# Three-layer transformer stack: three attention types, MLPs and a gated output

A Trainium2 kernel in Tile, and a series of changes to it. Each change is traced through the code, then its result is given.

The kernel keeps the activations in `x` as eight planes of 128 partitions by 256 tokens and runs three attention blocks, each followed by an MLP, then a gated output stage. Weights come from DRAM as chunks in the fixed list `order`; `W.pump` splits each chunk into high and low parts, and each `W.take()` hands out the next one. The Tensor engine multiplies into eight PSUM banks that `Banks` lends out, and the Vector and Scalar engines evacuate them. `Fill` holds generators whose steps are issued between attention units so that the Tensor engine has other matmuls to run. Tile derives the waits from the order in which the code issues accesses to each tile, so a matmul gets the right weights only if the calls to `W.take()` follow `order`.

## The inputs

The reference program's inputs, by name, type and shape:

~~~text
x: float32 [1, 256, 1024]
a_w_in: float32 [1, 1024, 3088]
a_w_gk2: float32 [1, 16, 512]
a_b_gk: float32 [1, 512]
a_onorm: float32 [1, 256]
a_w_out: float32 [1, 1024, 1024]
kv_norm: float32 [1024]
w_kv: float32 [1024, 256]
b_w_q: float32 [1, 1024, 1024]
b_sinks: float32 [1, 16]
b_w_out: float32 [1, 1024, 1024]
rel_table: float32 [32, 16]
ln_mix: float32 [2, 1024]
ln_mlp: float32 [2, 1024]
w_up: float32 [2, 1024, 4096]
w_down: float32 [2, 4096, 1024]
ln_final: float32 [1024]
p_2: float32 [1, 1, 256, 256]
norm_mix_g_2: float32 [1, 1024]
w_in_2: float32 [1, 1024, 5888]
b_gate_2: float32 [1, 2048]
q_norm_g_2: float32 [1, 128]
k_norm_g_2: float32 [1, 128]
rel_bias_2: float32 [32, 12]
w_out_a_2: float32 [1, 1024, 1024]
w_out_b_2: float32 [1, 256, 1024]
w_out_2: float32 [1, 1024, 1024]
norm_mlp_g_2: float32 [1, 1024]
w_ff1_2: float32 [1, 1024, 4096]
w_ff2_2: float32 [1, 4096, 1024]
norm_ple_g_2: float32 [1, 1024]
w_ple_gate_2: float32 [1, 1024, 1024]
w_ple_2: float32 [1, 256, 1024]
final_norm_g_2: float32 [1024]
~~~

## The kernel

This version passes the check below. Parts that the changes do not touch are left out, as marked.

~~~python
import math
from contextlib import ExitStack
import numpy as np
import concourse.bass as bass
import concourse.tile as tile
from concourse import mybir
from concourse._compat import with_exitstack
F32 = mybir.dt.float32
F32R = mybir.dt.float32r
U8 = mybir.dt.uint8
AF = mybir.ActivationFunctionType
ALU = mybir.AluOpType
AX = mybir.AxisListType
PSUM = bass.MemoryType.PSUM
DRAM = bass.MemoryType.DRAM
P = 128
T = 256
NK = 8
CH = 2048
EPS = 1e-6
NEG = -1e30
G_KV, G_MIX0, G_MIX1, G_MLP0, G_MLP1, G_FIN, G_MIX2, G_MLP2, G_PLE, G_OUT = range(10)
C_ONORM, C_BGK, C_BGATE, C_END = 80, 82, 86, 102
# ... lines 24 to 28 left out
class Weights:
    RAW, BUFS = 3, 4
# ... lines 31 to 36 left out
    def load_to(self, j):
        while self.n_load <= min(j, len(self.chunks) - 1):
            i = self.n_load
            t = self.raw.tile([P, CH], F32, tag="raw", name=f"raw{i}")
            if i == 0:
                for q in range(2):
                    sl = slice(q * CH // 2, (q + 1) * CH // 2)
                    self.nc.sync.dma_start(t[:, sl], self.chunks[i][:, sl])
            else:
                self.nc.sync.dma_start(t, self.chunks[i])
            self.loaded[i] = t
            self.n_load += 1
    def pump(self, n=1):
        nc = self.nc
        for _ in range(n):
            i = self.n_split
            if self.part is None:
                if i >= len(self.chunks) or i - min(self.live | {self.cur}) >= self.BUFS:
                    return
                if i - self.cur >= self.ahead:
                    return
                self.load_to(i)
                h = self.hi.tile([P, CH], F32R, tag="wh", name=f"wh{i}")
                l = self.lo.tile([P, CH], F32R, tag="wl", name=f"wl{i}")
                self.part = (h, l, self.loaded.pop(i), 0)
            h, l, t, q = self.part
            sl = slice(q * CH // 2, (q + 1) * CH // 2)
            nc.scalar.copy(h[:, sl], t[:, sl])
            nc.vector.tensor_tensor(l[:, sl], t[:, sl], h[:, sl].bitcast(F32), ALU.subtract)
            self.part = (h, l, t, 1)
            if q == 1:
                self.split[i] = (h, l)
                self.part = None
                self.n_split += 1
                self.load_to(self.n_split + self.RAW - 1)
    def take(self):
        i = self.cur
        while self.n_split <= i:
            self.pump()
        self.cur += 1
        self.live.add(i)
        return self.split.pop(i) + (i,)
    def done(self, w):
        self.live.remove(w[2])
class Banks:
    def __init__(self, pool):
        self.pool, self.idle, self.used = pool, list(range(8)), []
    def get(self, name):
        i = self.idle.pop(0)
        t = self.pool.tile([P, 512], F32, tag=f"b{i}", name=name)
        self.used.append((t, i))
        return t
    def done(self, *tiles):
        for t in tiles:
            j = next(j for j, u in enumerate(self.used) if u[0] is t)
            self.idle.append(self.used.pop(j)[1])
class Fill:
    def __init__(self, *gens):
        self.gens = list(gens)
    def add(self, *gens):
        self.gens.extend(gens)
    def run(self, n=None):
        while self.gens and n != 0:
            try:
                next(self.gens[0])
                n = None if n is None else n - 1
            except StopIteration:
                self.gens.pop(0)
@with_exitstack
def stack_kernel(ctx: ExitStack, tc: tile.TileContext, a, out):
    nc = tc.nc
    mm = nc.tensor.matmul
    cpool = ctx.enter_context(tc.tile_pool(name="consts", bufs=1))
    xpool = ctx.enter_context(tc.tile_pool(name="xg", bufs=1))
    npool = ctx.enter_context(tc.tile_pool(name="norm", bufs=2))
    wraw = ctx.enter_context(tc.tile_pool(name="wraw", bufs=Weights.RAW))
    whi = ctx.enter_context(tc.tile_pool(name="whi", bufs=Weights.BUFS))
    wlo = ctx.enter_context(tc.tile_pool(name="wlo", bufs=Weights.BUFS))
    B = Banks(ctx.enter_context(tc.tile_pool(name="ps", bufs=1, space=PSUM)))
    dpool = ctx.enter_context(tc.tile_pool(name="dram", bufs=1, space=DRAM))
    order = []
    def add(name, idx=None):
        ap = a[name]
        for i in range(ap.shape[0]) if idx is None else idx:
            order.append(ap[i])
    add("w_qk"), add("w_v"), add("w_gate"), add("w_oa")
    add("w_up0"), add("w_dn0")
    add("w_q1", [0, 1]), add("w_kv"), add("w_q1", [2, 3])
    add("w_o1k"), add("w_o1")
    add("w_up1"), add("w_dn1")
    add("w2_kava"), add("w2_qa"), add("w2_qb"), add("w2_kb"), add("w2_vb"), add("w2_vb2"), add("w2_g")
    add("w2_oa", [0, 1, 2]), add("w2_ob"), add("w2_oa", [3]), add("w2_o")
    add("w2_up"), add("w2_dn")
    add("w2_pg", [0, 1]), add("w2_ple"), add("w2_pg", [2, 3])
    W = Weights(tc, wraw, whi, wlo, order)
    x = cpool.tile([P, NK, T], F32, name="x")
    gains = cpool.tile([P, C_END], F32, name="gains")
    wglr = cpool.tile([P, NK, 16], F32, name="wglr")
    ident = cpool.tile([P, P], F32, name="ident")
    sinks = cpool.tile([P, 16], F32, name="sinks")
    ones = cpool.tile([P, 1], F32, name="ones")
    nc.vector.memset(ones, 1.0)
    nc.scalar.dma_start(gains, a["gains"])
    nc.scalar.dma_start(wglr, a["w_glr"])
    warm = cpool.tile([P, 1], F32, name="warm")
    nc.scalar.copy(warm, ones)
    for i in range(4):
        nc.sync.dma_start(x[:, 2 * i : 2 * i + 2, :], a["xT"][:, 2 * i : 2 * i + 2, :])
    W.load_to(0)
    nc.sync.dma_start(ident, a["ident"])
    W.load_to(2)
    nhalf = cpool.tile([P, 16], F32, name="nhalf")
    nc.vector.memset(nhalf, -0.5)
    def gcol(which, k):
        return gains[:, which * 8 + k : which * 8 + k + 1]
    def two(ps):
        return ps.rearrange("p (o t) -> p o t", o=2)
    def flat(t):
        return t.rearrange("p a b -> p (a b)")
    def twice(rb):
        return rb.unsqueeze(1).to_broadcast([P, 2, T])
    def new_x():
        xh = xpool.tile([P, NK, T], F32R, tag="xh", name="xh")
        xl = xpool.tile([P, NK, T], F32R, tag="xl", name="xl")
        return xh, xl
# ... lines 162 to 167 left out
    def square_into(acc, k, src, scale=1.0, first=0, eng=nc.gpsimd):
        if k == first:
            nc.scalar.activation(acc, src, AF.Square, scale=scale)
        else:
            sq = npool.tile([P, T], F32, tag="sq", name="sq")
            nc.scalar.activation(sq, src, AF.Square, scale=scale)
            eng.tensor_tensor(acc, acc, sq, ALU.add)
    def new_acc(tag="acc"):
        return npool.tile([P, T], F32, tag=tag, name=tag)
# ... lines 177 to 183 left out
    def rsqrt_small(src, n, scale, name):
        ms = npool.tile([P, 16], F32, tag="ms", name=name + "_ms")
        r = npool.tile([P, 16], F32, tag="rn", name=name + "_r", bufs=3)
# ... lines 187 to 198 left out
    def norm_bcast(r, name):
        ps = B.get(name + "_pb")
        bcast_cols(ps, r, 2)
        rb = npool.tile([P, T], F32, tag="rb", name=name + "_rb")
# ... lines 203 to 210 left out
    def tileA(w, i):
        return w[0][:, i * P : (i + 1) * P], w[1][:, i * P : (i + 1) * P]
    def colx(xs, k):
        return xs[0][:, k, :], xs[1][:, k, :]
    def pair_part(ps, w, xs, o, ks, nk=NK, i0=0):
        for k in ks:
            mmA(
                ps[:, o * T : (o + 1) * T], tileA(w, i0 + o * nk + k), colx(xs, k),
                first=(o == 0 and k == 0), last=(k == nk - 1),
            )
    def pair(xs, name, evac, own=False):
        w = W.take()
        ps = B.get(name)
        pair_part(ps, w, xs, 0, range(NK))
        W.pump()
        yield
        pair_part(ps, w, xs, 1, range(NK))
        W.done(w)
        evac(ps)
        if not own:
            B.done(ps)
        W.pump(2)
        yield
    def late_two(xs, name, late=6, mid=None):
        ws, pss = [], []
        for i in range(2):
            ws.append(W.take())
            pss.append(B.get(f"{name}{i}"))
            for o in range(2):
                pair_part(pss[i], ws[i], xs, o, range(late))
                W.pump()
        for o in range(2):
            pair_part(pss[0], ws[0], xs, o, range(late, NK))
        W.done(ws[0])
        r = mid() if mid else None
        for o in range(2):
            pair_part(pss[1], ws[1], xs, o, range(late, NK))
        W.done(ws[1])
        W.pump(2)
        return pss[0], pss[1], r
# ... lines 251 to 258 left out
    def halves(xs, t):
        return lambda k: tuple(z[:, k, t * P : (t + 1) * P] for z in xs)
    def parities(xs, t):
        return lambda k: tuple(z[:, k, :].rearrange("p (i r) -> p r i", r=2)[:, t, :] for z in xs)
    def groupB(xs, cols, name, evac, n=512):
        ps2 = [B.get(f"{name}_t{t}") for t in range(2)]
# ... lines 265 to 277 left out
        def __init__(self, gain, more=None):
            self.xs, self.acc, self.gain, self.more, self.late = new_x(), new_acc(), gain, more, []
# ... lines 280 to 294 left out
    def residual(ps, p, nxt, more=False):
        sl = slice(2 * p, 2 * p + 2)
        nc.vector.tensor_tensor(x[:, sl, :], x[:, sl, :], two(ps), ALU.add)
        B.done(ps)
        nxt.finish()
        nxt.start(2 * p, 2 * p + 1)
        if not more:
            nxt.finish()
    def next_x(g):
        return Next(lambda k: gcol(g, k))
    g0 = ExitStack()
    gp = g0.enter_context(tc.tile_pool(name="gla", bufs=1, reuse_waits="tile"))
    dsw = dpool.tile([16, 384], F32, name="dsw")
    dbb = dpool.tile([4, 2, 4, 256], F32, name="dbb")
    xs = new_x()
    acc = new_acc()
    wgh = gp.tile([P, NK, 16], F32R, name="wgh")
    wgl = gp.tile([P, NK, 16], F32R, name="wgl")
    for k in range(NK):
        split_x(xs, k, gcol(G_MIX0, k))
        if k == 1:
            nc.scalar.copy(wgh, wglr)
# ... lines 317 to 324 left out
    reset = gp.tile([P, 16, 64], F32, tag="v", name="reset")
    nc.gpsimd.memset(reset, 1.0)
    nc.gpsimd.memset(reset[:, :, 0:1], 0.0)
    attnT = gp.tile([P, 2, 4, P], F32, name="attnT")
# ... lines 329 to 346 left out
    wgk2 = gp.tile([16, 512], F32, name="wgk2")
    nc.gpsimd.dma_start(wgk2, a["w_gk2"])
    glr = gp.tile([16, T], F32, name="glr")
    nc.vector.tensor_tensor(glr, ps_glr[:16, :T], rb[:16], ALU.mult)
    B.done(ps_glr)
    q_s = gp.tile([P, 4, T], F32, tag="q", name="q_s")
    k_s = gp.tile([P, 4, T], F32, tag="k", name="k_s")
# ... lines 354 to 363 left out
    maskf = gp.tile([P, P], F32, tag="sg", name="maskf", bufs=2)
    nc.gpsimd.dma_start(maskf, a["maskg"])
    maskg = gp.tile([P, P], U8, name="maskg")
    nc.gpsimd.tensor_copy(maskg, maskf)
    tabs = gp.tile([32, 28], F32, tag="tabs", name="tabs")
    nc.gpsimd.dma_start(tabs, a["tabs"])
    oh = gp.tile([32, 1664], F32, tag="og_h", name="oh")
    nc.gpsimd.dma_start(oh, a["oh"])
    neg = gp.tile([16, 1664], F32, tag="og_l", name="neg")
    nc.gpsimd.dma_start(neg, a["neg"].partition_broadcast(16))
    def biases():
        bb = gp.tile([16, 1664], F32, tag="os", name="bb")
# ... lines 376 to 391 left out
    ga = gp.tile([P, 4, T], F32, tag="ga", name="ga")
    gm = gp.tile([P, 4, T], F32, tag="gm", name="gm")
# ... lines 394 to 405 left out
    bc = gp.tile([P, 16, 64], F32, tag="bc", name="bc")
    E1 = gp.tile([P, 4, T], F32, tag="E1", name="E1")
    E2 = gp.tile([P, 4, T], F32, tag="E2", name="E2")
    E3 = gp.tile([P, 16, 64], F32, tag="E3", name="E3")
    dl = gp.tile([P, 4, 4], F32, name="dl")
    E3h = E3.rearrange("p (h c) i -> p h (c i)", h=4)
    def gla_k(p):
        return lambda ps: nc.vector.tensor_tensor(k_s[:, 2 * p : 2 * p + 2, :], two(ps), rb2, ALU.mult)
    def gla_v(cg):
        def evac(t, ps):
            nc.scalar.activation(v[:, t, cg * 512 : (cg + 1) * 512], ps, AF.Copy, scale=r_nat[:, t : t + 1])
        return evac
    gate = gp.tile([P, 8, T], F32, tag="gate", name="gate")
    def gla_gate(p):
        def evac(ps):
            gg = gate[:, 2 * p : 2 * p + 2, :]
            nc.vector.tensor_tensor(gg, two(ps), rb2, ALU.mult)
            sg = gp.tile([P, 2, T], F32, tag="sg", name=f"sg{p}", bufs=2)
# ... lines 424 to 426 left out
    F = Fill(
# ... lines 428 to 436 left out
    v = gp.tile([P, 2, 1024], F32, tag="v", name="v")
# ... lines 438 to 449 left out
    for t in range(2):
        ps = B.get(f"sc{t}")
        ts_ = slice(t * P, (t + 1) * P)
        for h in range(4):
            mm(ps[:, h * P : (h + 1) * P], E2[:, h, ts_], q_s[:, h, ts_], start=True, stop=True)
# ... lines 455 to 461 left out
    kdn = gp.tile([P, 2, 4, P], F32, tag="k", name="kdn")
# ... lines 463 to 470 left out
    S = [gp.tile([P, 4, T], F32, tag=tg, name=f"S{c}") for c, tg in enumerate(("ga", "gm", "bc"))]
# ... lines 472 to 497 left out
    o_s = gp.tile([P, 4, 2, T], F32, tag="os", name="o_s")
    sqs = [gp.tile([P, 2, 2, T], F32, tag=f"E{hp + 1}", name=f"sqs{hp}") for hp in range(2)]
    og = (gp.tile([P, 8, T], F32R, tag="og_h", name="og_h"), gp.tile([P, 8, T], F32R, tag="og_l", name="og_l"))
    def gla_out(h):
        ps = B.get(f"o{h}")
        for vt in range(2):
            vc = slice(h * T + vt * P, h * T + vt * P + P)
            for t in range(2):
                mm(
                    ps[:, vt * T + t * P : vt * T + (t + 1) * P], v[:, t, vc], attnT[:, t, h, :],
                    start=(vt == 0 and t == 0), stop=False, skip_group_check=True,
                )
            for c in range(1, 4):
# ... lines 511 to 518 left out
        B.done(ps)
    def gla_stats(hp):
        ps = B.get(f"ost{hp}")
        for o in range(2):
            for t in range(2):
                c = 2 * o + t
                mm(ps[:, c : c + 1], sqs[hp][:, o, 0, t * P : (t + 1) * P], ones, start=True, stop=True)
        r = rsqrt_small(ps[:, 0:4], 4, 1.0 / 256, f"on{hp}")
        B.done(ps)
        return r
    def gla_norm(hp, r_o):
        ps = B.get(f"orb{hp}")
        bcast_cols(ps, r_o, 4)
        for o in range(2):
            h = 2 * hp + o
            for vt in range(2):
                nc.vector.scalar_tensor_tensor(
                    o_s[:, h, vt], o_s[:, h, vt], gains[:, C_ONORM + vt : C_ONORM + vt + 1],
                    ps[:, o * T : (o + 1) * T], ALU.mult, ALU.mult,
                )
            nc.scalar.copy(og[0][:, 2 * h : 2 * h + 2, :], o_s[:, h])
        for o in range(2):
            h = 2 * hp + o
            sl = slice(2 * h, 2 * h + 2)
            nc.vector.tensor_tensor(og[1][:, sl, :], o_s[:, h], og[0][:, sl, :].bitcast(F32), ALU.subtract)
        B.done(ps)
    gla_out(0), gla_out(1)
    F.run(1)
    r01 = gla_stats(0)
    F.run(1)
    gla_out(2)
    gla_norm(0, r01)
    F.run(2)
    gla_out(3)
    nxt = next_x(G_MLP0)
    accs = [B.get(f"oa{p}") for p in range(4)]
    for c in range(4):
        w = W.take()
        if c < 3:
            for kk in range(2):
                k = 2 * c + kk
                for o in range(8):
                    mmA(
                        accs[o // 2][:, (o % 2) * T : (o % 2 + 1) * T], tileA(w, kk * 8 + o), colx(og, k),
                        first=(k == 0 and o % 2 == 0), last=False,
                    )
                    if o == 3 and k == 1:
                        r23 = gla_stats(1)
                    if o == 3 and k == 2:
                        gla_norm(1, r23)
                W.pump(2)
            W.done(w)
        else:
            for p in range(4):
                for o in range(2 * p, 2 * p + 2):
                    for kk in range(2):
                        mmA(
                            accs[p][:, (o % 2) * T : (o % 2 + 1) * T], tileA(w, kk * 8 + o), colx(og, 6 + kk),
                            first=False, last=(kk == 1),
                        )
                residual(accs[p], p, nxt, more=(p < 3))
            W.done(w)
            W.pump(2)
    xs, acc = nxt.xs, nxt.acc
    g0.close()
    def mlp(xs, acc, nxt_of, name):
        with tc.tile_pool(name=name, bufs=1, reuse_waits="tile") as mp:
            uh = mp.tile([P, 32, T], F32R, name="uh")
            ul = mp.tile([P, 32, T], F32R, name="ul")
            def evac(p, rb, pump=True):
                def go(ps):
                    t = mp.tile([P, 2, T], F32, tag="t", name=f"t{p}", bufs=2)
                    s = mp.tile([P, 2, T], F32, tag="s", name=f"s{p}", bufs=2)
                    nc.vector.scalar_tensor_tensor(t, two(ps), 0.0, twice(rb), ALU.max, ALU.mult)
                    if pump:
                        W.pump()
                    sl = slice(2 * p, 2 * p + 2)
                    nc.scalar.activation(s, t, AF.Square)
                    nc.scalar.copy(uh[:, sl, :], s)
                    nc.vector.tensor_tensor(ul[:, sl, :], s, uh[:, sl, :].bitcast(F32), ALU.subtract)
                return go
            p0, p1, r = late_two(xs, name + "u", mid=lambda: norm_stats(name, acc))
            keep = []
            def hold(ps):
                keep.append(ps)
# ... lines 604 to 615 left out
            B.done(p2)
            Fill(*[pair(xs, f"{name}u{p}", evac(p, rb)) for p in range(3, 16)]).run()
            nxt = nxt_of()
            for o in range(8):
                ps = B.get(f"{name}d{o}")
                for kh in range(2):
                    w = W.take()
                    for k in range(16):
                        mmA(
                            ps[:, :T], tileA(w, k), (uh[:, kh * 16 + k, :], ul[:, kh * 16 + k, :]),
                            first=(kh == 0 and k == 0), last=(kh == 1 and k == 15),
                        )
                        if k == 7:
# ... lines 629 to 636 left out
        return nxt.xs, nxt.acc
    xs, acc = mlp(xs, acc, lambda: next_x(G_MIX1), "m0")
    s1 = ExitStack()
    sp = s1.enter_context(tc.tile_pool(name="swa", bufs=1, reuse_waits="tile"))
    biasS = sp.tile([P, 16, T], F32, name="biasS")
# ... lines 642 to 646 left out
    xk = (sp.tile([P, NK, T], F32R, name="xkh"), sp.tile([P, NK, T], F32R, name="xkl"))
    for k in range(NK):
        split_x(xk, k, gcol(G_KV, k))
    p0, p1, r_nat = late_two(xs, "q1", late=7, mid=lambda: norm_stats("n1", acc))
    w = W.take()
    ps_kv = B.get("kv")
# ... lines 653 to 666 left out
    qT = sp.tile([P, 8, 2, P], F32, name="qT")
    def q_evac(p):
        def go(ps):
            nc.vector.scalar_tensor_tensor(
                rev(qT[:, 2 * p : 2 * p + 2]), ps.rearrange("p (o t i) -> p o t i", o=2, t=2), 0.125,
                rb.rearrange("p (t i) -> p t i", t=2).unsqueeze(1).to_broadcast([P, 2, 2, P]), ALU.mult, ALU.mult,
            )
        return go
    q_evac(0)(p0)
    kT2 = sp.tile([P, 2, T], F32, name="kT2")
# ... lines 677 to 682 left out
    vs = sp.tile([P, 2, 2, 65], F32, name="vs")
# ... lines 684 to 692 left out
    oT = (sp.tile([P, 8, T], F32R, name="oT_h"), sp.tile([P, 8, T], F32R, name="oT_l"))
    s_of, st_of, pt_of, ot_of = {}, {}, {}, {}
    def swa_scores(f):
        s = s_of[f] = sp.tile([P, 2, 384], F32, tag="s", name=f"s{f}", bufs=3)
        st = st_of[f] = sp.tile([P, 16], F32, tag="st", name=f"st{f}", bufs=4)
        kv = f // 4
        for j in range(2):
            h, p0 = 2 * f + j, 64 * j
            ps = B.get(f"S{f}{j}")
            mm(ps[:, 0:P], qT[p0 : p0 + 64, f, 0, :], kT2[p0 : p0 + 64, kv, 0:P], start=True, stop=True)
            mm(ps[:, P:384], qT[p0 : p0 + 64, f, 1, :], kT2[p0 : p0 + 64, kv, :], start=True, stop=True)
            for n, (lo, hi, b) in enumerate(((0, P, biasS[:, h, P:T]), (P, 384, biasS[:, h, :]))):
                nc.vector.tensor_tensor_reduce(
                    s[:, j, lo:hi], ps[:, lo:hi], b, 1.0, sinks[:, h : h + 1], ALU.add, ALU.max,
                    st[:, 2 * j + n : 2 * j + n + 1],
                )
            B.done(ps)
        nc.vector.tensor_scalar(st[:, 4:8], st[:, 0:4], -1.0, None, ALU.mult)
        nc.vector.tensor_tensor(
            st[:, 12:16].rearrange("p (j n) -> p j n", j=2), st[:, 4:8].rearrange("p (j n) -> p j n", j=2),
            sinks[:, 2 * f : 2 * f + 2].unsqueeze(2).to_broadcast([P, 2, 2]), ALU.add,
        )
        for j in range(2):
            for n, (lo, hi) in enumerate(((0, P), (P, 384))):
                c = 2 * j + n
                nc.scalar.activation(s[:, j, lo:hi], s[:, j, lo:hi], AF.Exp, bias=st[:, 4 + c : 5 + c])
        nc.scalar.activation(st[:, 12:16], st[:, 12:16], AF.Exp)
    def swa_T(f):
        s, st = s_of.pop(f), st_of[f]
        pt = pt_of[f] = sp.tile([P, 2, 3, P], F32, tag="pt", name=f"pt{f}", bufs=2)
        for j in range(2):
            ps = B.get(f"T{f}{j}")
            for b in range(3):
                nc.tensor.transpose(ps[:, b * P : (b + 1) * P], s[:, j, b * P : (b + 1) * P], ident)
            nc.scalar.copy(pt[:, j], ps[:, :384].rearrange("p (b i) -> p b i", b=3))
            B.done(ps)
    def swa_values(f):
        kv, pt, st = f // 4, pt_of.pop(f), st_of.pop(f)
        ps = B.get(f"O{f}")
        vv = [vs[:, t, kv, :] for t in range(2)]
        po = ps[:, :260].rearrange("p (j t d) -> p j t d", j=2, t=2)
        for j in range(2):
            mm(po[:, j, 0, :], pt[:, j, 0, :], vv[0], start=True, stop=True)
            mm(po[:, j, 1, :], pt[:, j, 1, :], vv[0], start=True, stop=False)
            mm(po[:, j, 1, :], pt[:, j, 2, :], vv[1], start=False, stop=True)
        rs_ = st[:, 8:12].rearrange("p (j t) -> p j t", j=2)
        nc.vector.tensor_tensor(rs_, po[:, :, :, 64], st[:, 12:16].rearrange("p (j t) -> p j t", j=2), ALU.add)
        nc.vector.reciprocal(rs_, rs_)
        ot = ot_of[f] = sp.tile([P, 2, 2, 64], F32, tag="ot", name=f"ot{f}", bufs=2)
        nc.vector.tensor_tensor(
            ot.rearrange("p t j d -> p j t d"), po[:, :, :, 0:64],
            rs_.unsqueeze(3).to_broadcast([P, 2, 2, 64]), ALU.mult,
        )
        B.done(ps)
    def swa_oT(f):
        ot = ot_of.pop(f)
        ps = B.get(f"OT{f}")
        for t in range(2):
            nc.tensor.transpose(ps[:, t * P : (t + 1) * P], ot[:, t].rearrange("p j d -> p (j d)"), ident)
        src = rev(ps[:, :T].rearrange("p (t i) -> p t i", t=2))
        oh = oT[0][:, f, :].rearrange("p (t i) -> p t i", t=2)
        ol = oT[1][:, f, :].rearrange("p (t i) -> p t i", t=2)
        nc.scalar.copy(oh, src)
        nc.vector.tensor_tensor(ol, src, oh.bitcast(F32), ALU.subtract)
        B.done(ps)
    okw = {}
    def swa_out(f, accs):
        if f % 4 == 0:
            okw[0] = W.take()
        for o in range(4):
            mmA(
                accs[o // 2][:, (o % 2) * T : (o % 2 + 1) * T], tileA(okw[0], (f % 4) * 4 + o), colx(oT, f),
                first=(f == 0 and o % 2 == 0), last=(f == 7),
            )
        if f % 4 == 3:
            W.done(okw[0])
    W.ahead = 2
    F = Fill(pair(xs, "q12", q_evac(2)), pair(xs, "q13", q_evac(3)))
    F.run(1)
    swa_scores(0)
    F.run(1)
    swa_scores(1)
    F.run(1)
    swa_T(0)
    accs = None
    for f in range(8):
        F.run(1)
        if f == 5:
            W.ahead = W.BUFS
        if f >= 3:
            accs = accs or [B.get(f"o1k{p}") for p in range(2)]
            swa_out(f - 3, accs)
        if f + 1 < 8:
            swa_T(f + 1)
        if f + 2 < 8:
            swa_scores(f + 2)
        swa_values(f)
        if f >= 1:
            swa_oT(f - 1)
        if f < 7:
            W.pump()
    swa_out(5, accs)
    nxt = next_x(G_MLP1)
    swa_oT(7)
    swa_out(6, accs)
    W.pump()
    w0 = W.take()
    p0 = B.get("o12")
    for o in range(2):
        pair_part(p0, w0, oT, o, range(7))
    swa_out(7, accs)
    for p in range(2):
        residual(accs[p], p, nxt, more=(p == 0))
    for o in range(2):
        pair_part(p0, w0, oT, o, [7])
    residual(p0, 2, nxt)
    W.done(w0)
    w0 = W.take()
    p1 = B.get("o13")
    for o in range(2):
        pair_part(p1, w0, oT, o, range(8))
        W.pump()
    W.done(w0)
    residual(p1, 3, nxt)
    W.pump(2)
    xs, acc = nxt.xs, nxt.acc
    s1.close()
    g12 = cpool.tile([P, 8], F32, name="g12")
    nc.vector.tensor_tensor(g12, gains[:, 8 * G_FIN : 8 * G_FIN + 8], gains[:, 8 * G_MIX2 : 8 * G_MIX2 + 8], ALU.mult)
    acc2 = new_acc("acc2")
    def next_two():
        return Next(
            lambda k: g12[:, k : k + 1], lambda k: square_into(acc2, k, x[:, k, :], scale=gcol(G_FIN, k))
        )
    xs, acc = mlp(xs, acc, next_two, "m1")
    g2 = ExitStack()
    bp = g2.enter_context(tc.tile_pool(name="mix2", bufs=1, reuse_waits="tile"))
    tabs2 = bp.tile([P, 16, T], F32, tag="gz", name="tabs2").rearrange("p a b -> p (a b)")
# ... lines 831 to 841 left out
    zqk = [bp.tile([P, 10, P], F32, tag=f"oa{t}", name=f"zqk{t}") for t in range(2)]
    va = bp.tile([P, 2, T], F32, tag="va", name="va")
# ... lines 844 to 866 left out
    tmp = npool.tile([P, 16], F32, tag="tmp", name="n2_t")
# ... lines 868 to 871 left out
    rn = cpool.tile([P, 4], F32, name="rn")
# ... lines 873 to 881 left out
    rb1 = npool.tile([P, T], F32, tag="rb1", name="rb1", bufs=1)
    nc.scalar.copy(rb1, psb[:, :T])
    rb = npool.tile([P, T], F32, tag="rb", name="rb_2")
    nc.scalar.copy(rb, psb[:, T:])
    B.done(psb)
    rb2 = twice(rb)
    def heads(ps):
        return ps.rearrange("p (h d) -> p h d", d=P)
    def scaled(dst, src, t):
        nc.scalar.activation(dst, src, AF.Copy, scale=rn[:, 2 + t : 3 + t])
# ... lines 892 to 896 left out
    qaT = bp.tile([P, 8, T], F32, tag="qaT", name="qaT")
    kaT = bp.tile([P, 2, T], F32, tag="kaT", name="kaT")
    rq = bp.tile([P, 2, 8], F32, name="rq")
    CA = 128.0**-0.5
    def rope_token_half(t):
        z = zqk[t]
        w1 = bp.tile([P, 10, P], F32, tag="kbT", name=f"rp1{t}")
        w2 = bp.tile([P, 10, P], F32, tag="vb", name=f"rp2{t}")
        ss = bp.tile([P, 16], F32, tag="rss", name=f"rss{t}", bufs=2)
# ... lines 906 to 909 left out
        w1 = bp.tile([P, 10, P], F32, tag="kbT", name=f"rp1b{t}")
# ... lines 911 to 925 left out
    def rope_finish(z, w1, w2, rr):
        nc.vector.tensor_tensor(z, w1, w2, ALU.add)
        nc.vector.tensor_tensor(
            z[:, 0:2, :], z[:, 0:2, :], rr[:, 0:2].unsqueeze(2).to_broadcast([P, 2, P]), ALU.mult
        )
    def rope_transposes(t):
        z = zqk[t]
        tsl = slice(t * P, (t + 1) * P)
        for i, (lo, n) in enumerate(((0, 2), (2, 4), (6, 4))):
            ps = B.get(f"rt{t}{i}")
            for j in range(n):
                nc.tensor.transpose(ps[:, j * P : (j + 1) * P], z[:, lo + j, :], ident)
            dst = kaT[:, :, tsl] if i == 0 else qaT[:, lo - 2 : lo - 2 + n, tsl]
            nc.scalar.copy(dst, heads(ps[:, : n * P]))
            B.done(ps)
    qbT = bp.tile([P, 6, 2, P], F32, name="qbT")
    def by_parity(ap):
        return ap.rearrange("p (i r) -> p r i", r=2)
    def qb_evac(p):
        def go(ps):
            for o in range(2):
                nc.vector.scalar_tensor_tensor(
                    rev(qbT[:, 2 * p + o]), by_parity(ps[:, o * T : (o + 1) * T]), 0.125, by_parity(rb),
                    ALU.mult, ALU.mult,
                )
        return go
    def kb_evac(p):
        def go(ps):
            for o in range(2):
                nc.vector.tensor_tensor(
                    kbT[:, 2 * p + o], by_parity(ps[:, o * T : (o + 1) * T]), by_parity(rb), ALU.mult
                )
        return go
    rs = cpool.tile([P, 2], F32, name="rs")
    def vb_evac(c0, n):
        def go(t, ps):
            nc.scalar.activation(vb[:, t, c0 : c0 + n], ps[:, :n], AF.Copy, scale=rs[:, t : t + 1])
        return go
    def qa1_evac(t, ps):
        scaled(zqk[t][:, 6:10, :], heads(ps), t)
    F = Fill(groupB(xs, halves, "qa1", qa1_evac))
    F.run(4)
    ps = B.get("rs")
    for t in range(2):
        mm(ps[:, t : t + 1], by_parity(rb)[0:1, t, :], ones[0:1, :], start=True, stop=True)
    nc.vector.tensor_copy(rs, ps[:, 0:2])
    B.done(ps)
    F.add(*[pair(xs, f"qb{p}", qb_evac(p)) for p in range(3)])
    half0 = rope_token_half(0)
    F.run(2)
    rope_finish(*half0)
    half1 = rope_token_half(1)
    F.run(4)
    rope_transposes(0)
    rope_finish(*half1)
    kbT = bp.tile([P, 6, 2, P], F32, tag="kbT", name="kbT")
    vb = bp.tile([P, 2, 768], F32, tag="vb", name="vb")
    gz = bp.tile([P, 16, T], F32, tag="gz", name="gz")
    def gz_evac(p):
        return lambda ps: nc.vector.tensor_tensor(gz[:, 2 * p : 2 * p + 2, :], two(ps), rb2, ALU.mult)
    F.add(*[pair(xs, f"kb{p}", kb_evac(p)) for p in range(3)])
    F.add(groupB(xs, parities, "vb", vb_evac(0, 512)), groupB(xs, parities, "vb2", vb_evac(512, 256), n=256))
    F.add(*[pair(xs, f"g{p}", gz_evac(p)) for p in range(8)])
    W.ahead = 2
    F.run(5)
    rope_transposes(1)
    F.run(1)
    oaT = (bp.tile([P, 8, T], F32R, tag="oa0", name="oa_h"), bp.tile([P, 8, T], F32R, tag="oa1", name="oa_l"))
    pr_of, pt_of = {}, {}
    def a_scores(h):
        kv = h // 4
        pr = pr_of[h] = bp.tile([P, 2, T], F32, tag="pr", name=f"pa{h}", bufs=3)
        st = bp.tile([P, 8], F32, tag="st", name=f"sta{h}", bufs=4)
        ps = B.get(f"SA{h}")
        for t in range(2):
            mm(ps[:, t * T : (t + 1) * T], qaT[:, h, t * P : (t + 1) * P], kaT[:, kv, :], start=True, stop=True)
        nc.vector.tensor_reduce(st[:, 0:2], two(ps), AX.X, ALU.max, negate=True)
        nc.vector.tensor_tensor(st[:, 2:4], st[:, 0:2], rq[:, :, h], ALU.mult)
        for t in range(2):
            nc.scalar.activation(
                pr[:, t, :], ps[:, t * T : (t + 1) * T], AF.Exp, bias=st[:, 2 + t : 3 + t], scale=rq[:, t, h : h + 1],
                accum_out=st[:, 4 + t : 5 + t],
            )
        B.done(ps)
        nc.vector.reciprocal(st[:, 6:8], st[:, 4:6])
        for t in range(2):
            nc.vector.tensor_scalar(pr[:, t, :], pr[:, t, :], st[:, 6 + t : 7 + t], None, ALU.mult)
    def a_T(h):
# ... lines 1014 to 1018 left out
        pt = pt_of[h] = bp.tile([P, 2, T], F32, tag="pt", name=f"pta{h}", bufs=2)
        nc.scalar.copy(pt, two(ps))
        B.done(ps)
    def a_values(h):
        kv, pt = h // 4, pt_of.pop(h)
        po = B.get(f"OA{h}")
        for kt in range(2):
            mm(po[:, :T], va[:, kt, kv * P : (kv + 1) * P], pt[:, kt, :], start=(kt == 0), stop=(kt == 1))
        nc.scalar.copy(oaT[0][:, h, :], po[:, :T])
        nc.vector.tensor_tensor(oaT[1][:, h, :], po[:, :T], oaT[0][:, h, :].bitcast(F32), ALU.subtract)
        B.done(po)
    def units(scores, transposes, values, n, fill):
        scores(0)
        F.run(1)
        scores(1)
        F.run(1)
        transposes(0)
        for u in range(n):
            if u + 2 < n:
                scores(u + 2)
            f0, f1 = fill(u)
            F.run(f0)
            if u + 1 < n:
                transposes(u + 1)
            F.run(f1)
            values(u)
    biasB = {}
    def b_bias(u):
        t, hh = u // 4, u % 4
        biasB[u] = bp.tile([P, 512], F32, tag="biasB", name=f"biasB{u}", bufs=4)
        nc.gpsimd.dma_start(
            biasB[u].rearrange("p (b k) -> p b k", b=4),
            bass.AP(dbb.tensor, dbb.offset + (hh * 2 + t) * 1024, [[1, P], [256, 4], [1, P]]),
        )
    for u in range(4):
        b_bias(u)
    def a_fill(u):
        nc.vector.scalar_tensor_tensor(x[:, u, :], x[:, u, :], gcol(G_FIN, u), rb1, ALU.mult, ALU.mult)
        return 1, int(u % 4 == 1)
    units(a_scores, a_T, a_values, 8, a_fill)
    obT = (bp.tile([P, 2, T], F32R, tag="kaT", name="ob_h"), bp.tile([P, 2, T], F32R, tag="va", name="ob_l"))
    st_of, po_of = {}, {}
    def b_scores(u):
        t, hh = u // 4, u % 4
        p0 = 64 * (hh % 2)
        pr = pr_of[u] = bp.tile([P, 512], F32, tag="pr", name=f"pb{u}", bufs=3)
        st = st_of[u] = bp.tile([P, 8], F32, tag="st", name=f"stb{u}", bufs=4)
        ps = B.get(f"SB{u}")
        for b, (g, tk) in enumerate(((0, 1 - t), (0, t), (1, t), (2, t))):
            f = (4 * g + hh) // 2
            mm(
                ps[:, b * P : (b + 1) * P], qbT[p0 : p0 + 64, f, t, :], kbT[p0 : p0 + 64, f, tk, :],
                start=True, stop=True,
            )
        nc.vector.tensor_tensor_reduce(pr, ps, biasB.pop(u), 1.0, 3 * NEG, ALU.add, ALU.max, st[:, 0:1])
        B.done(ps)
        if u + 4 < 8:
            b_bias(u + 4)
        nc.vector.tensor_scalar(st[:, 1:2], st[:, 0:1], -1.0, None, ALU.mult)
        nc.scalar.activation(pr, pr, AF.Exp, bias=st[:, 1:2], accum_out=st[:, 2:3])
    def b_T(u):
        pr, st = pr_of.pop(u), st_of[u]
        pt = pt_of[u] = bp.tile([P, 4, P], F32, tag="pt", name=f"ptb{u}", bufs=2)
        ps = B.get(f"TB{u}")
        for b in range(4):
            nc.tensor.transpose(ps[:, b * P : (b + 1) * P], pr[:, b * P : (b + 1) * P], ident)
        nc.scalar.copy(pt, heads(ps))
        B.done(ps)
        nc.vector.reciprocal(st[:, 3:4], st[:, 2:3])
    ob_tok = [bp.tile([P, T], F32, name=f"ob_tok{t}") for t in range(2)]
    def b_values(u):
        t, hh = u // 4, u % 4
        pt, st = pt_of.pop(u), st_of.pop(u)
        po = B.get(f"OB{u}")
        for b, (g, tk) in enumerate(((0, 1 - t), (0, t), (1, t), (2, t))):
            c = (4 * g + hh) * 64
            mm(po[:, :64], pt[:, b, :], vb[:, tk, c : c + 64], start=(b == 0), stop=(b == 3))
        nc.vector.tensor_scalar(ob_tok[t][:, hh * 64 : hh * 64 + 64], po[:, :64], st[:, 3:4], None, ALU.mult)
        B.done(po)
    def b_oT(t):
        ps = B.get(f"OBT{t}")
        for f in range(2):
            nc.tensor.transpose(ps[:, f * P : (f + 1) * P], ob_tok[t][:, f * P : (f + 1) * P], ident)
        src = rev(heads(ps[:, :T]))
        oh = obT[0].rearrange("p f (i r) -> p r f i", r=2)[:, t]
        ol = obT[1].rearrange("p f (i r) -> p r f i", r=2)[:, t]
        nc.scalar.copy(oh, src)
        nc.vector.tensor_tensor(ol, src, oh.bitcast(F32), ALU.subtract)
        B.done(ps)
    def b_fill(u):
        if u == 4:
            W.ahead = W.BUFS
            b_oT(0)
        return 1, u % 2
    def gate_sigmoid(p, side):
        for f in (8 * side + 2 * p, 8 * side + 2 * p + 1):
            nc.scalar.activation(gz[:, f, :], gz[:, f, :], AF.Sigmoid, bias=gains[:, C_BGATE + f : C_BGATE + f + 1])
    def ya_evac(p):
        def go(ps):
            sl = slice(2 * p, 2 * p + 2)
            nc.vector.tensor_tensor(gz[:, sl, :], two(ps), gz[:, sl, :], ALU.mult)
        return go
    def ya_pair(p):
        gate_sigmoid(p, 0)
        yield from pair(oaT, f"ya{p}", ya_evac(p))
    F.add(*[ya_pair(p) for p in range(3)])
    units(b_scores, b_T, b_values, 8, b_fill)
    F.run(1)
    b_oT(1)
    F.run()
    cm = (bp.tile([P, 8, T], F32R, tag="qaT", name="cm_h"), bp.tile([P, 8, T], F32R, tag="kbT", name="cm_l"))
    yc = gz[:, 8:16, :]
    def cm_of(p):
        sl = slice(2 * p, 2 * p + 2)
        nc.gpsimd.tensor_tensor(yc[:, sl, :], yc[:, sl, :], gz[:, sl, :], ALU.add)
        nc.scalar.copy(cm[0][:, sl, :], yc[:, sl, :])
    def cm_low(p):
        sl = slice(2 * p, 2 * p + 2)
        nc.vector.tensor_tensor(cm[1][:, sl, :], yc[:, sl, :], cm[0][:, sl, :].bitcast(F32), ALU.subtract)
    gate_sigmoid(0, 1)
    w = W.take()
    for p in range(4):
        ps = B.get(f"yb{p}")
        for o in range(2):
            pair_part(ps, w, obT, o, range(2), nk=2, i0=4 * p)
        nc.vector.tensor_tensor(yc[:, 2 * p : 2 * p + 2, :], two(ps), yc[:, 2 * p : 2 * p + 2, :], ALU.mult)
        B.done(ps)
        if p < 3:
            gate_sigmoid(1 + p, 1)
            cm_of(p)
        if p > 0:
            cm_low(p - 1)
    W.done(w)
    F = Fill(ya_pair(3))
    F.run()
    cm_of(3)
    cm_low(3)
    nxt = next_x(G_MLP2)
    p0, p1, _ = late_two(cm, "o2")
    residual(p0, 0, nxt, more=True)
    residual(p1, 1, nxt)
    Fill(*[pair(cm, f"o2{p}", lambda ps, p=p: residual(ps, p, nxt), own=True) for p in (2, 3)]).run()
    xs, acc = nxt.xs, nxt.acc
    g2.close()
    xs, acc = mlp(xs, acc, lambda: next_x(G_PLE), "m2")
    with tc.tile_pool(name="ple", bufs=1, reuse_waits="tile") as lp:
        pT = lp.tile([P, 2, T], F32, name="pT")
        nc.sync.dma_start(pT, a["pT"])
        ph = lp.tile([P, 2, T], F32R, name="ph")
        pl = lp.tile([P, 2, T], F32R, name="pl")
        nc.scalar.copy(ph, pT)
        nc.vector.tensor_tensor(pl, pT, ph.bitcast(F32), ALU.subtract)
        p0, p1, r = late_two(xs, "pg", late=7, mid=lambda: norm_stats("n4", acc))
        e = lp.tile([P, 8, T], F32, name="e")
        w = W.take()
        for p in range(4):
            ps = B.get(f"e{p}")
            for o in range(2):
                pair_part(ps, w, (ph, pl), o, range(2), nk=2, i0=4 * p)
            nc.scalar.copy(e[:, 2 * p : 2 * p + 2, :], two(ps))
            B.done(ps)
            if p == 0:
                rb = norm_bcast(r, "n4")
        W.done(w)
        W.pump(2)
        ysq = lp.tile([P, NK, T], F32, name="ysq")
        y = lp.tile([P, NK, T], F32, name="y")
        def ple_tiles(*tiles):
            zs = []
            for ps, k in tiles:
                z = lp.tile([P, T], F32, tag="z", name=f"z{k}", bufs=4)
# ... lines 1190 to 1192 left out
            for z, k in zs:
# ... lines 1194 to 1196 left out
                if 1 <= k < 6:
                    nc.gpsimd.tensor_tensor(ysq[:, 0, :], ysq[:, 0, :], ysq[:, k, :], ALU.add)
                nc.vector.tensor_scalar(y[:, k, :], x[:, k, :], gcol(G_OUT, k), None, ALU.mult)
        n5 = B.get("n5")
        yt = [[B.get(f"y{t}{hf}") for hf in range(2)] for t in range(2)]
        def ple_sums(k):
            for t in range(2):
                tsl = slice(t * P, (t + 1) * P)
                nc.tensor.transpose(yt[t][k // 4][:, (k % 4) * P : (k % 4 + 1) * P], y[:, k, tsl], ident)
            for i in {5: (0,), 6: (6,), 7: (7,)}.get(k, ()):
                for t in range(2):
                    mm(
                        n5[:, t : t + 1], ysq[:, i, t * P : (t + 1) * P], ones, start=(i == 0 and t == 0),
                        stop=(i == 7), skip_group_check=True,
                    )
# ... lines 1212 to 1229 left out
        yo = lp.tile([P, 2, 2, 512], F32, name="yo")
# ... lines 1231 to 1245 left out
def _pack_whole(w):
    return np.ascontiguousarray(w.reshape(2, P, 8, P).transpose(1, 2, 0, 3).reshape(1, P, CH))
def _pack_k(w, nk):
    n = w.shape[1]
    return np.ascontiguousarray(w.reshape(NK // nk, nk, P, n).transpose(0, 2, 1, 3).reshape(NK // nk, P, CH))
# ... lines 1251 to 1292 left out
def _inputs(d):
    d = {k: np.asarray(v) for k, v in d.items()}
    m = dict(_constants())
    col = lambda g: g.reshape(-1, P).T
    m["gains"] = np.ascontiguousarray(
        np.concatenate(
# ... lines 1299 to 1332 left out
    m["w2_g"] = _pack_a(w[:, 3840:5888])
    m["w2_ob"] = _pack_whole(d["w_out_b_2"][0])
    m["w2_oa"] = _pack_a(d["w_out_a_2"][0])
    m["w2_o"] = _pack_a(d["w_out_2"][0])
    m["w2_up"] = _pack_a(d["w_ff1_2"][0])
    m["w2_dn"] = _pack_down(d["w_ff2_2"][0])
# ... lines 1339 to 1344 left out
def build(arrays):
    import concourse.bacc as bacc
    nc = bacc.Bacc("TRN2", target_bir_lowering=False, num_devices=1)
    a = {
        n: nc.dram_tensor(f"in_{n}", v.shape, mybir.dt.from_np(v.dtype), kind="ExternalInput").ap()
        for n, v in arrays.items()
    }
    out = nc.dram_tensor("out_0", (T, NK * P), F32, kind="ExternalOutput").ap()
# ... lines 1353 to 1364 left out
~~~

## The check

Each version is built for the chip and then run in the instruction-level simulator with its race detector on. The run must end, and the outputs must be finite and agree with the reference within bounds. A version can fail by a data race (a PSUM bank conflict among them), a semaphore race, a deadlock, NaN or inf, wrong values, a read of memory that it has not written, or a refusal by the build. The simulator fills memory that was never written with NaN and refuses most reads of bytes that still belong to an earlier tile. Tile gives a tile its slot at its first write; tiles of one tag take their slots in the order in which the code first writes them, while other ready work may be reordered; a deadlock over slots is found when the kernel is built.

## Change 1, to the kernel above

~~~diff
--- before.py
+++ after.py
@@ -125,7 +125,7 @@
     add("w_o1k"), add("w_o1")
     add("w_up1"), add("w_dn1")
     add("w2_kava"), add("w2_qa"), add("w2_qb"), add("w2_kb"), add("w2_vb"), add("w2_vb2"), add("w2_g")
-    add("w2_oa", [0, 1, 2]), add("w2_ob"), add("w2_oa", [3]), add("w2_o")
+    add("w2_oa"), add("w2_ob"), add("w2_o")
     add("w2_up"), add("w2_dn")
     add("w2_pg", [0, 1]), add("w2_ple"), add("w2_pg", [2, 3])
     W = Weights(tc, wraw, whi, wlo, order)
@@ -562,11 +562,11 @@
                         accs[o // 2][:, (o % 2) * T : (o % 2 + 1) * T], tileA(w, kk * 8 + o), colx(og, k),
                         first=(k == 0 and o % 2 == 0), last=False,
                     )
-                    if o == 3 and k == 1:
-                        r23 = gla_stats(1)
-                    if o == 3 and k == 2:
-                        gla_norm(1, r23)
                 W.pump(2)
+                if k == 0:
+                    r23 = gla_stats(1)
+                if k == 1:
+                    gla_norm(1, r23)
             W.done(w)
         else:
             for p in range(4):
@@ -789,13 +789,11 @@
         swa_values(f)
         if f >= 1:
             swa_oT(f - 1)
-        if f < 7:
-            W.pump()
+        W.pump()
     swa_out(5, accs)
     nxt = next_x(G_MLP1)
     swa_oT(7)
     swa_out(6, accs)
-    W.pump()
     w0 = W.take()
     p0 = B.get("o12")
     for o in range(2):
@@ -1054,7 +1052,7 @@
         b_bias(u)
     def a_fill(u):
         nc.vector.scalar_tensor_tensor(x[:, u, :], x[:, u, :], gcol(G_FIN, u), rb1, ALU.mult, ALU.mult)
-        return 1, int(u % 4 == 1)
+        return 1, u % 2
     units(a_scores, a_T, a_values, 8, a_fill)
     obT = (bp.tile([P, 2, T], F32R, tag="kaT", name="ob_h"), bp.tile([P, 2, T], F32R, tag="va", name="ob_l"))
     st_of, po_of = {}, {}
@@ -1121,7 +1119,7 @@
     def ya_pair(p):
         gate_sigmoid(p, 0)
         yield from pair(oaT, f"ya{p}", ya_evac(p))
-    F.add(*[ya_pair(p) for p in range(3)])
+    F.add(*[ya_pair(p) for p in range(4)])
     units(b_scores, b_T, b_values, 8, b_fill)
     F.run(1)
     b_oT(1)
@@ -1130,10 +1128,8 @@
     yc = gz[:, 8:16, :]
     def cm_of(p):
         sl = slice(2 * p, 2 * p + 2)
-        nc.gpsimd.tensor_tensor(yc[:, sl, :], yc[:, sl, :], gz[:, sl, :], ALU.add)
+        nc.vector.tensor_tensor(yc[:, sl, :], yc[:, sl, :], gz[:, sl, :], ALU.add)
         nc.scalar.copy(cm[0][:, sl, :], yc[:, sl, :])
-    def cm_low(p):
-        sl = slice(2 * p, 2 * p + 2)
         nc.vector.tensor_tensor(cm[1][:, sl, :], yc[:, sl, :], cm[0][:, sl, :].bitcast(F32), ALU.subtract)
     gate_sigmoid(0, 1)
     w = W.take()
@@ -1145,14 +1141,8 @@
         B.done(ps)
         if p < 3:
             gate_sigmoid(1 + p, 1)
-            cm_of(p)
-        if p > 0:
-            cm_low(p - 1)
+        cm_of(p)
     W.done(w)
-    F = Fill(ya_pair(3))
-    F.run()
-    cm_of(3)
-    cm_low(3)
     nxt = next_x(G_MLP2)
     p0, p1, _ = late_two(cm, "o2")
     residual(p0, 0, nxt, more=True)
~~~

The change lists w2_oa contiguously, queues all four ya_pair units before units(b_scores, ...), moves gla_stats(1) and gla_norm(1, r23) after W.pump(2), shifts pumps and fill counts, and merges cm_low into cm_of on nc.vector. Two things are to be checked: whether the takes by ya_pair and the yb loop follow the chunk order, and whether og[0] and og[1] for heads 2 and 3 are written before k reaches 4.

`W.take()` returns chunk `self.cur` and then adds one, so chunks go out in call order. `Fill.run` always advances `self.gens[0]`: the `g` pairs take `w2_g` first, then `ya_pair(0)` to `ya_pair(3)` take the four `w2_oa` chunks. The `F.run()` after `b_oT(1)` has `n=None` and empties the list, so the take before the yb loop gets `w2_ob`, and `late_two` starts on `w2_o`. All four ya products are then in `gz[:, 0:8, :]`, and `cm_of(p)` stands after the yb product of the same p. The larger count from `a_fill` only issues steps of the same queue earlier.

`gla_norm(1, r23)` handles h 2 and 3, which are planes 4 to 7 of `og[0]` and `og[1]`. It is called at the end of k 1, and `r23` is made at the end of k 0. The first reader of plane 4 is k 4, in c 2, three values of k later. Tile makes those matmuls wait for the writes, so both places hold.

Verdict: it passes the check.

Result: the version passed the check.

## Change 2, to the kernel above

~~~diff
--- before.py
+++ after.py
@@ -1121,7 +1121,7 @@
     def ya_pair(p):
         gate_sigmoid(p, 0)
         yield from pair(oaT, f"ya{p}", ya_evac(p))
-    F.add(*[ya_pair(p) for p in range(3)])
+    F.add(ya_pair(0), ya_pair(1))
     units(b_scores, b_T, b_values, 8, b_fill)
     F.run(1)
     b_oT(1)
~~~

The change queues only ya_pair(0) and ya_pair(1) in F before units(b_scores, ...), where ya_pair(0) to ya_pair(2) stood. Two things are to be checked: whether the W.take() before the yb loop returns the w2_ob chunk, and whether gz[:, 4:6, :] holds the gated ya product when cm_of(2) reads it.

The list reads `add("w2_oa", [0, 1, 2]), add("w2_ob"), add("w2_oa", [3]), add("w2_o")`, and `W.take()` hands chunks out strictly in that order. `F` now holds `ya_pair(0)` and `ya_pair(1)`, which take `w2_oa` 0 and 1. The next take is the one before the yb loop, and it returns `w2_oa` 2. The loop reads it with `i0=4 * p` and `nk=2` as if it were `w2_ob`. `Fill(ya_pair(3))` then takes `w2_ob`, and `late_two(cm, "o2")` takes `w2_oa` 3 and `w2_o` 0, so all later takes are one chunk behind.

`gz[:, 4:6, :]` gets its gate input from `gz_evac(2)`. Its sigmoid and product would come from `gate_sigmoid(2, 0)` and `ya_evac(2)`, both inside `ya_pair(2)`, which is no longer queued. `cm_of(2)`, called in the yb loop at p 2, adds the raw gate input to `yc[:, 4:6, :]`.

The wrong take is met first, since it feeds the yb product of p 0. Shapes and slots all fit, so the fault shows only as wrong values.

Verdict: it gives wrong values.

Result: the version gave wrong values.

~~~text
output 0 (1, 256, 1024): relative error 1.353e+00 (under 2e-2 is asked for); farthest at (0, 82, 9): -5.333165168762207 for 1.7707198858261108
~~~

## Change 3, to the kernel above

~~~diff
--- before.py
+++ after.py
@@ -789,8 +789,7 @@
         swa_values(f)
         if f >= 1:
             swa_oT(f - 1)
-        if f < 7:
-            W.pump()
+        W.pump()
     swa_out(5, accs)
     nxt = next_x(G_MLP1)
     swa_oT(7)
@@ -1052,10 +1051,7 @@
         )
     for u in range(4):
         b_bias(u)
-    def a_fill(u):
-        nc.vector.scalar_tensor_tensor(x[:, u, :], x[:, u, :], gcol(G_FIN, u), rb1, ALU.mult, ALU.mult)
-        return 1, int(u % 4 == 1)
-    units(a_scores, a_T, a_values, 8, a_fill)
+    units(a_scores, a_T, a_values, 8, lambda u: (1, u % 2))
     obT = (bp.tile([P, 2, T], F32R, tag="kaT", name="ob_h"), bp.tile([P, 2, T], F32R, tag="va", name="ob_l"))
     st_of, po_of = {}, {}
     def b_scores(u):
@@ -1121,7 +1117,7 @@
     def ya_pair(p):
         gate_sigmoid(p, 0)
         yield from pair(oaT, f"ya{p}", ya_evac(p))
-    F.add(*[ya_pair(p) for p in range(3)])
+    F.add(ya_pair(0), ya_pair(1))
     units(b_scores, b_T, b_values, 8, b_fill)
     F.run(1)
     b_oT(1)
~~~

The change pumps weights after every swa iteration, replaces a_fill by a lambda returning (1, u % 2), and queues only ya_pair(0) and ya_pair(1) before the b units. Two things are to be checked: whether x carries the G_FIN gain and rb1 scaling when residual adds to it, and whether every w2_oa and w2_ob chunk is taken by the matmuls written for it.

In the code before the diff, `units` calls `a_fill(u)` for u 0 to 7, and each call multiplies `x[:, u, :]` by `gcol(G_FIN, u)` and `rb1`; eight calls cover all `NK` planes. The new lambda returns only the two counts. `x` therefore still holds its unnormalised value when `residual(p0, 0, nxt, more=True)` adds the `o2` product to it, and the gain and `rb1` are missing from that sum in every plane.

The list keeps `w2_oa` 0 to 2, then `w2_ob`, then `w2_oa` 3. The two queued pairs take `w2_oa` 0 and 1, so the `W.take()` before the yb loop returns `w2_oa` 2 in place of `w2_ob`. `ya_pair(3)` then takes `w2_ob`, and `late_two` starts on `w2_oa` 3. `cm_of(2)` reads `gz[:, 4:6, :]` without sigmoid or product.

The wrong chunk is met first, because the yb loop runs before any `residual` of this block reads `x`. The added swa pump is harmless: `pump` starts no new chunk once `i - self.cur >= self.ahead` or `BUFS` chunks are held. The output is wrong on both counts.

Verdict: it gives wrong values.

Result: the version gave wrong values.

~~~text
output 0 (1, 256, 1024): relative error 1.314e+00 (under 2e-2 is asked for); farthest at (0, 44, 92): -3.1085150241851807 for 3.690582275390625
~~~

## Change 4, on top of change 1

~~~diff
--- before.py
+++ after.py
@@ -125,7 +125,7 @@
     add("w_o1k"), add("w_o1")
     add("w_up1"), add("w_dn1")
     add("w2_kava"), add("w2_qa"), add("w2_qb"), add("w2_kb"), add("w2_vb"), add("w2_vb2"), add("w2_g")
-    add("w2_oa"), add("w2_ob"), add("w2_o")
+    add("w2_oa", [0, 1]), add("w2_ob"), add("w2_oa", [2, 3]), add("w2_o")
     add("w2_up"), add("w2_dn")
     add("w2_pg", [0, 1]), add("w2_ple"), add("w2_pg", [2, 3])
     W = Weights(tc, wraw, whi, wlo, order)
@@ -786,6 +786,7 @@
             swa_T(f + 1)
         if f + 2 < 8:
             swa_scores(f + 2)
+        W.pump()
         swa_values(f)
         if f >= 1:
             swa_oT(f - 1)
@@ -974,8 +975,12 @@
     rope_finish(*half0)
     half1 = rope_token_half(1)
     F.run(4)
+    for k in range(4):
+        nc.vector.scalar_tensor_tensor(x[:, k, :], x[:, k, :], gcol(G_FIN, k), rb1, ALU.mult, ALU.mult)
     rope_transposes(0)
     rope_finish(*half1)
+    for k in range(4, NK):
+        nc.vector.scalar_tensor_tensor(x[:, k, :], x[:, k, :], gcol(G_FIN, k), rb1, ALU.mult, ALU.mult)
     kbT = bp.tile([P, 6, 2, P], F32, tag="kbT", name="kbT")
     vb = bp.tile([P, 2, 768], F32, tag="vb", name="vb")
     gz = bp.tile([P, 16, T], F32, tag="gz", name="gz")
@@ -1052,7 +1057,7 @@
         b_bias(u)
     def a_fill(u):
         nc.vector.scalar_tensor_tensor(x[:, u, :], x[:, u, :], gcol(G_FIN, u), rb1, ALU.mult, ALU.mult)
-        return 1, u % 2
+        return 1, int(u % 4 == 1)
     units(a_scores, a_T, a_values, 8, a_fill)
     obT = (bp.tile([P, 2, T], F32R, tag="kaT", name="ob_h"), bp.tile([P, 2, T], F32R, tag="va", name="ob_l"))
     st_of, po_of = {}, {}
@@ -1115,23 +1120,25 @@
         def go(ps):
             sl = slice(2 * p, 2 * p + 2)
             nc.vector.tensor_tensor(gz[:, sl, :], two(ps), gz[:, sl, :], ALU.mult)
+            if p >= 2:
+                cm_of(p)
         return go
     def ya_pair(p):
         gate_sigmoid(p, 0)
         yield from pair(oaT, f"ya{p}", ya_evac(p))
-    F.add(*[ya_pair(p) for p in range(4)])
+    F.add(ya_pair(0), ya_pair(1))
     units(b_scores, b_T, b_values, 8, b_fill)
     F.run(1)
     b_oT(1)
     F.run()
     cm = (bp.tile([P, 8, T], F32R, tag="qaT", name="cm_h"), bp.tile([P, 8, T], F32R, tag="kbT", name="cm_l"))
     yc = gz[:, 8:16, :]
+    gate_sigmoid(0, 1), gate_sigmoid(1, 1)
     def cm_of(p):
         sl = slice(2 * p, 2 * p + 2)
         nc.vector.tensor_tensor(yc[:, sl, :], yc[:, sl, :], gz[:, sl, :], ALU.add)
         nc.scalar.copy(cm[0][:, sl, :], yc[:, sl, :])
         nc.vector.tensor_tensor(cm[1][:, sl, :], yc[:, sl, :], cm[0][:, sl, :].bitcast(F32), ALU.subtract)
-    gate_sigmoid(0, 1)
     w = W.take()
     for p in range(4):
         ps = B.get(f"yb{p}")
@@ -1139,10 +1146,15 @@
             pair_part(ps, w, obT, o, range(2), nk=2, i0=4 * p)
         nc.vector.tensor_tensor(yc[:, 2 * p : 2 * p + 2, :], two(ps), yc[:, 2 * p : 2 * p + 2, :], ALU.mult)
         B.done(ps)
-        if p < 3:
-            gate_sigmoid(1 + p, 1)
-        cm_of(p)
+        if p < 2:
+            gate_sigmoid(2 + p, 1)
     W.done(w)
+    F.add(ya_pair(2), ya_pair(3))
+    F.run(1)
+    cm_of(0)
+    F.run(1)
+    cm_of(1)
+    F.run()
     nxt = next_x(G_MLP2)
     p0, p1, _ = late_two(cm, "o2")
     residual(p0, 0, nxt, more=True)
~~~

The change moves w2_ob between w2_oa halves, runs ya_pair(2) and ya_pair(3) after the yb loop, adds a swa pump, adds G_FIN scaling loops over x near rope_transposes(0), and changes a_fill's returned count. Two things are to be checked: whether W.take() calls follow the new chunk order, and whether each x[:, k, :] is multiplied by gcol(G_FIN, k) and rb1 exactly once.

The list is now `w2_oa` 0 and 1, `w2_ob`, `w2_oa` 2 and 3, `w2_o`. `F` gets `ya_pair(0)` and `ya_pair(1)` before the b units, and both have run by the end of the b units. The `W.take()` before the yb loop is the third and returns `w2_ob`. `F.add(ya_pair(2), ya_pair(3))` follows the loop and takes `w2_oa` 2 and 3, so `late_two` begins on `w2_o`. The takes match the list.

`rb1` is written before the rope steps. The first new loop multiplies `x[:, k, :]` by `gcol(G_FIN, k)` and `rb1` for k 0 to 3, and the second does so for k 4 to 7. All eight planes are scaled once there. `a_fill` still contains the same `scalar_tensor_tensor` on `x[:, u, :]`, and `units(a_scores, a_T, a_values, 8, a_fill)` calls it for u 0 to 7.

Each plane is thus multiplied twice, and `x` carries the gain squared and `rb1` squared as factors. `residual` adds the `o2` product to that, and the following norms and the output start from wrong values.

Verdict: it gives wrong values.

Result: the version gave wrong values.

~~~text
output 0 (1, 256, 1024): relative error 5.142e-01 (under 2e-2 is asked for); farthest at (0, 184, 358): -1.6656261682510376 for 0.7528737187385559
~~~

## Change 5, on top of change 1

~~~diff
--- before.py
+++ after.py
@@ -125,7 +125,7 @@
     add("w_o1k"), add("w_o1")
     add("w_up1"), add("w_dn1")
     add("w2_kava"), add("w2_qa"), add("w2_qb"), add("w2_kb"), add("w2_vb"), add("w2_vb2"), add("w2_g")
-    add("w2_oa"), add("w2_ob"), add("w2_o")
+    add("w2_oa", [0, 1]), add("w2_ob"), add("w2_oa", [2, 3]), add("w2_o")
     add("w2_up"), add("w2_dn")
     add("w2_pg", [0, 1]), add("w2_ple"), add("w2_pg", [2, 3])
     W = Weights(tc, wraw, whi, wlo, order)
@@ -786,6 +786,7 @@
             swa_T(f + 1)
         if f + 2 < 8:
             swa_scores(f + 2)
+        W.pump()
         swa_values(f)
         if f >= 1:
             swa_oT(f - 1)
@@ -974,8 +975,12 @@
     rope_finish(*half0)
     half1 = rope_token_half(1)
     F.run(4)
+    for k in range(4):
+        nc.vector.scalar_tensor_tensor(x[:, k, :], x[:, k, :], gcol(G_FIN, k), rb1, ALU.mult, ALU.mult)
     rope_transposes(0)
     rope_finish(*half1)
+    for k in range(4, NK):
+        nc.vector.scalar_tensor_tensor(x[:, k, :], x[:, k, :], gcol(G_FIN, k), rb1, ALU.mult, ALU.mult)
     kbT = bp.tile([P, 6, 2, P], F32, tag="kbT", name="kbT")
     vb = bp.tile([P, 2, 768], F32, tag="vb", name="vb")
     gz = bp.tile([P, 16, T], F32, tag="gz", name="gz")
@@ -1050,10 +1055,7 @@
         )
     for u in range(4):
         b_bias(u)
-    def a_fill(u):
-        nc.vector.scalar_tensor_tensor(x[:, u, :], x[:, u, :], gcol(G_FIN, u), rb1, ALU.mult, ALU.mult)
-        return 1, u % 2
-    units(a_scores, a_T, a_values, 8, a_fill)
+    units(a_scores, a_T, a_values, 8, lambda u: (1, u % 2))
     obT = (bp.tile([P, 2, T], F32R, tag="kaT", name="ob_h"), bp.tile([P, 2, T], F32R, tag="va", name="ob_l"))
     st_of, po_of = {}, {}
     def b_scores(u):
@@ -1115,23 +1117,25 @@
         def go(ps):
             sl = slice(2 * p, 2 * p + 2)
             nc.vector.tensor_tensor(gz[:, sl, :], two(ps), gz[:, sl, :], ALU.mult)
+            if p >= 2:
+                cm_of(p)
         return go
     def ya_pair(p):
         gate_sigmoid(p, 0)
         yield from pair(oaT, f"ya{p}", ya_evac(p))
-    F.add(*[ya_pair(p) for p in range(4)])
+    F.add(ya_pair(0), ya_pair(1))
     units(b_scores, b_T, b_values, 8, b_fill)
     F.run(1)
     b_oT(1)
     F.run()
     cm = (bp.tile([P, 8, T], F32R, tag="qaT", name="cm_h"), bp.tile([P, 8, T], F32R, tag="kbT", name="cm_l"))
     yc = gz[:, 8:16, :]
+    gate_sigmoid(0, 1), gate_sigmoid(1, 1)
     def cm_of(p):
         sl = slice(2 * p, 2 * p + 2)
         nc.vector.tensor_tensor(yc[:, sl, :], yc[:, sl, :], gz[:, sl, :], ALU.add)
         nc.scalar.copy(cm[0][:, sl, :], yc[:, sl, :])
         nc.vector.tensor_tensor(cm[1][:, sl, :], yc[:, sl, :], cm[0][:, sl, :].bitcast(F32), ALU.subtract)
-    gate_sigmoid(0, 1)
     w = W.take()
     for p in range(4):
         ps = B.get(f"yb{p}")
@@ -1139,10 +1143,15 @@
             pair_part(ps, w, obT, o, range(2), nk=2, i0=4 * p)
         nc.vector.tensor_tensor(yc[:, 2 * p : 2 * p + 2, :], two(ps), yc[:, 2 * p : 2 * p + 2, :], ALU.mult)
         B.done(ps)
-        if p < 3:
-            gate_sigmoid(1 + p, 1)
-        cm_of(p)
+        if p < 2:
+            gate_sigmoid(2 + p, 1)
     W.done(w)
+    F.add(ya_pair(2), ya_pair(3))
+    F.run(1)
+    cm_of(0)
+    F.run(1)
+    cm_of(1)
+    F.run()
     nxt = next_x(G_MLP2)
     p0, p1, _ = late_two(cm, "o2")
     residual(p0, 0, nxt, more=True)
~~~

The change moves w2_ob between w2_oa halves, runs ya_pair(2) and ya_pair(3) after the yb loop, adds a swa pump, and replaces a_fill's x scaling by loops near rope_transposes(0). Two things are to be checked: whether each x[:, k, :] is scaled exactly once before residual adds to it, and whether every cm_of(p) follows its ya and yb products in gz while W.take() matches the chunk order.

`rb1` is copied from `psb` before the rope steps. The two new loops multiply `x[:, k, :]` by `gcol(G_FIN, k)` and `rb1` for k 0 to 3 and 4 to 7. The `a_fill` that did so is gone, and the lambda in its place returns only counts. Each of the eight planes is scaled once, ahead of `residual(p0, 0, nxt, more=True)`.

The list is `w2_oa` 0 and 1, `w2_ob`, `w2_oa` 2 and 3, `w2_o`. `ya_pair(0)` and `ya_pair(1)` have run by the end of the b units, the yb loop takes `w2_ob`, the later `ya_pair(2)` and `ya_pair(3)` take `w2_oa` 2 and 3, and `late_two` starts on `w2_o`. Side-1 sigmoids 0 and 1 precede the loop; 2 and 3 are issued at the end of p 0 and p 1, ahead of their products.

The yb loop has finished before any `cm_of`. `cm_of(0)` and `cm_of(1)` are called directly; `ya_evac` calls `cm_of(2)` and `cm_of(3)` right after their ya products. Four calls write all eight planes of `cm` before `late_two` reads them.

Verdict: it passes the check.

Result: the version passed the check.

## Change 6, on top of change 1

~~~diff
--- before.py
+++ after.py
@@ -1052,7 +1052,7 @@
         b_bias(u)
     def a_fill(u):
         nc.vector.scalar_tensor_tensor(x[:, u, :], x[:, u, :], gcol(G_FIN, u), rb1, ALU.mult, ALU.mult)
-        return 1, u % 2
+        return 1, int(u % 4 == 1)
     units(a_scores, a_T, a_values, 8, a_fill)
     obT = (bp.tile([P, 2, T], F32R, tag="kaT", name="ob_h"), bp.tile([P, 2, T], F32R, tag="va", name="ob_l"))
     st_of, po_of = {}, {}
~~~

The change makes a_fill return int(u % 4 == 1) instead of u % 2 as its second count, so fewer F steps run during the a units. Two things are to be checked: whether kbT and vb are fully written before b_scores and b_values read them, and whether the F steps left over still finish gz and take their weights in the listed order before the yb loop.

`units` calls `F.run(1)` twice, then `F.run(f0)` and `F.run(f1)` for eight u. The a units now run 2 + 8 + 2 = 12 steps, where `u % 2` gave 14. With `F.run(5)` and `F.run(1)` ahead of them, 18 steps stand between the `F.add` of the kb, vb, vb2 and g generators and `b_scores(0)`; three more stand before `b_values(0)`. The kernel printed at the top, which passes, has this same `a_fill` return, the same queue as far as the g pairs and the same 18 and 21 steps. Its `kb_evac` and `vb_evac` writes precede those reads, and here they sit at identical positions.

`Fill.run` advances only `self.gens[0]`. The g steps left over run in the b units ahead of the four ya pairs, so `gz_evac(p)` writes a slice of `gz` before `gate_sigmoid` and `ya_evac` touch it. `F.run()` after `b_oT(1)` empties the queue. Takes therefore go `w2_g`, `w2_oa` 0 to 3, then `w2_ob` for the yb loop.

Verdict: it passes the check.

Result: the version passed the check.

## Change 7, on top of change 5

~~~diff
--- before.py
+++ after.py
@@ -562,11 +562,11 @@
                         accs[o // 2][:, (o % 2) * T : (o % 2 + 1) * T], tileA(w, kk * 8 + o), colx(og, k),
                         first=(k == 0 and o % 2 == 0), last=False,
                     )
+                    if o == 3 and k == 1:
+                        r23 = gla_stats(1)
+                    if o == 3 and k == 2:
+                        gla_norm(1, r23)
                 W.pump(2)
-                if k == 0:
-                    r23 = gla_stats(1)
-                if k == 1:
-                    gla_norm(1, r23)
             W.done(w)
         else:
             for p in range(4):
~~~

The change moves gla_stats(1) and gla_norm(1, r23) from after W.pump(2) at k 0 and 1 into the o loop at o == 3 for k 1 and 2. Two things are to be checked: whether og[0] and og[1] for heads 2 and 3 are written before the matmuls of k 4 read them, and whether B has idle banks for ost1 and orb1 while accs is held.

`gla_norm(1, r23)` covers h 2 and 3, so it writes planes 4 to 7 of `og[0]` and `og[1]`. It is now called at o 3 of k 2, in c 1, and `r23` is made at o 3 of k 1. The matmuls of k 0 to 3 read planes 0 to 3, which `gla_norm(0, r01)` wrote before the loop. Plane 4 is first read at k 4, in c 2, after all writes to it, so Tile makes those matmuls wait.

`accs` holds four of the eight banks. `gla_stats(1)` gets one bank and returns it with `B.done(ps)`; `gla_norm` then gets one and returns it too, so each adds only a fifth. The move crosses `mmA` calls and, for `gla_norm`, a `W.done` and a `W.take`; none of them borrows a bank.

The calls still fall between matmuls of open `accs` groups. The Trainium skill's PSUM page says that a starting matmul clears the written bits of its own 2 KiB bank only. Each [P, 512] F32 tile is one such bank, so the partial sums stay intact.

Verdict: it passes the check.

Result: the version passed the check.
